# A change to a kernel

A Trainium2 kernel in raw Bass. Each change is traced through the code before it is run; then its result is given, and at the end why.

## The inputs

From the reference program:

~~~python
D_MODEL = 1024
BATCH = 1
SEQ = 256
DEPTH = 1
HG_HEADS = 8
HG_KEY_DIM = 128
HG_VAL_DIM = D_MODEL // HG_HEADS
HG_KEY = HG_HEADS * HG_KEY_DIM
HG_VAL = HG_HEADS * HG_VAL_DIM
HG_CHUNK = 64
SG_GROUPS = 8
SG_GROUP_DIM = 64
SG_WIDTH = SG_GROUPS * SG_GROUP_DIM
SG_CHUNK = 128
FFN_HIDDEN = ((8 * D_MODEL // 3 + 255) // 256) * 256
PLE_DIM = 256
EPS = 1e-6
IN_SPLITS = (HG_KEY, HG_KEY, HG_KEY, HG_VAL, HG_VAL, SG_WIDTH, SG_WIDTH, D_MODEL, D_MODEL)
N_IN = HG_KEY * 3 + HG_VAL * 2 + SG_WIDTH * 2 + D_MODEL * 2
HEAD_DIM_A = 64
N_HEADS_A = 8
WIDTH_A = N_HEADS_A * HEAD_DIM_A
DILATED_BRANCHES = ((128, 1), (512, 4), (2048, 16))
N_HEADS_B = 8
QK_NOPE_DIM = 64
QK_ROPE_DIM = 32
V_HEAD_DIM = 64
QK_HEAD_DIM_B = QK_NOPE_DIM + QK_ROPE_DIM
Q_LORA_RANK = 768
KV_LORA_RANK = 256
WIDTH_B = N_HEADS_B * V_HEAD_DIM
ROPE_THETA = 10000.0
MIX_WIDTH = WIDTH_A + WIDTH_B
D_FF = 4 * D_MODEL
REL_BUCKETS = 32
REL_MAX_DIST = 2048
Q_BLOCK = 128
IN_WIDTH = sum(IN_SPLITS_2)
def setup_inputs(seed=0):
    out = dict(first_inputs(seed))
    for name, value in second_inputs(seed + 1).items():
        if name != "x":
            out[name + "_2"] = value
    return out
def setup_inputs(seed=0):
    import zlib
    import numpy as np
    out = dict(_drawn_inputs(seed))
    spreads = {}
    factors = {'sg_ln_b': 5.306,
     'norm_mix_g_2': 5.322,
     'qnorm_a_g_2': 8.0,
     'knorm_a_g_2': 8.0,
     'cq_norm_g_2': 8.0,
     'ckv_norm_g_2': 8.0,
     'qnorm_b_g_2': 8.0,
     'knorm_b_g_2': 8.0,
     'norm_ffn_g_2': 5.669}
    for name, (base, spread) in spreads.items():
        noise = np.random.default_rng([zlib.crc32(name.encode()), seed]).standard_normal(out[name].shape)
        drawn = base * np.exp(spread * noise) if base else spread * noise
        out[name] = __import__('jax').numpy.asarray(drawn.astype(out[name].dtype))
    for name, factor in factors.items():
        out[name] = (out[name] * factor).astype(out[name].dtype)
    return out
~~~

## The kernel

This version passes the check below. Parts that the changes do not touch are left out, as marked.

~~~python
from contextlib import ExitStack
import numpy as np
import concourse.bass as bass
from concourse import mybir
F32 = mybir.dt.float32
F32R = mybir.dt.float32r
I32 = mybir.dt.int32
ALU = mybir.AluOpType
ACT = mybir.ActivationFunctionType
AX = mybir.AxisListType.X
P = 128
T = 256
D = 1024
DT = D // P
UNIT = 2048
RING = 3
SLOTS = 4
HEADS = 8
FFN = 2816
# ... lines 20 to 25 left out
U_ZI, U_GA, U_ZG, U_GB = 16, 20, 24, 28
U_WB, U_WA, U_WOUT, U_PLE = 32, 34, 38, 42
U_F1 = 43
PAIRS1 = FFN // 256
U_PG = U_F1 + 3 * PAIRS1
U_CQ = U_PG + 4
U_CKV, U_QA, U_KR, U_KA = U_CQ + 3, U_CQ + 4, U_CQ + 6, U_CQ + 7
U_VA, U_UK, U_UQ = U_CQ + 9, U_CQ + 11, U_CQ + 12
U_WO = U_UQ + 3
U_F2 = U_WO + 4
# ... lines 36 to 41 stand in the diff
                  ("ffn_post", 8), ("mix2", 8), ("cq", 6), ("ckv", 2), ("ffn2", 8), ("qa", 1), ("ka", 1),
                  ("qb", 1), ("kb", 1), ("qb_swap", 1), ("kb_swap", 1)):
    PAR[_name] = _at
# ... lines 45 to 71 left out
def fill_counts():
    before, count = [], [0] * RING
# ... lines 74 to 79 left out
SIGNALS = {
    "sq": dict(n1=2, n2=4, n3=4, n4=4, n5=4, n6=4),
    "st": dict(n1=1, o=1, n3=1, n5=1, c=1, n6=1),
    "rx": dict(n1=1, o=1, n3=1, n5=1, c=1, n6=1),
    "bc": dict(n1=1, o=4, n3=1, n5=1, c=1, n6=1),
    "bcs": dict(n1=1, n3=1, n5=1, c=1, n6=1),
    "y": dict(a=2, m=4, c=4),
    "hi": dict(n1=4, a=2, m=4, n3=4, ff=4, n5=4, c=4, n6=4),
    "lo": dict(n1=4, a=2, m=4, n3=4, ff=4, n5=4, c=4, n6=4),
}
FOLDED = ("n1", "n3", "n5", "n6")
NORMS = ("n1", "n3", "n5", "c", "n6")
TOKEN = dict(mo=(2, 0, 1, 7), ff=(3, 4, 5, 6))
# ... lines 93 to 98 stand in the diff
    return (u - U_Q[0]) // 6 * 4 + (u - U_Q[0]) % 6 - 2
def before(kind, stage):
    stages = list(SIGNALS[kind])
# ... lines 102 to 112 left out
def build_blocks(nc, w, xT, pT, par, cst, lvl, sgw, sgb, lnr, rel, oneh, maskb, pos, out):
    scratch = nc.dram_tensor("bias_scratch", [HEADS, 512], F32, kind="Internal").ap()
    ctx = ExitStack()
    with ctx:
        def sb(name, shape, dt=F32):
            return ctx.enter_context(nc.sbuf_tensor(name, shape, dt))
        sems = {}
        def sem(name):
            if name not in sems:
                sems[name] = ctx.enter_context(nc.semaphore(name))
            return sems[name]
        whi = sb("whi", [P, SLOTS, UNIT], F32R)
# ... lines 125 to 132 stand in the diff
        cst_s = sb("cst_s", [P, NCST])
        lvl_s = sb("lvl_s", [P, 7, P], I32)
        lb = sb("lb", [P, 3, 16])
        rx = sb("rx", [P, 2, P])
        bcs = sb("bcs", [P, T])
        nt = sb("nt", [P, 4, 32])
        eps_s = sb("eps_s", [P, 4])
        rtok = sb("rtok", [P, len(NORMS), 4])
        gqk = sb("gqk", [P, 1])
        half_s = sb("half_s", [P, 4])
        nti = sb("nti", [P, 32], I32)
        rs = sb("rs", [P, 32])
        warm = sb("warm", [P, 1])
        ps = [ctx.enter_context(nc.psum_tensor(f"ps{b}", [P, 512], F32)) for b in range(8)]
        def view(at, tiles, inner=T):
            return work[:, at * T:(at + tiles) * T].rearrange("p (n t) -> p n t", t=inner)
        def col(name, k=0, a=0, b=P):
            return par_s[a:b, PAR[name] + k:PAR[name] + k + 1]
        def two(ap):
            return ap.rearrange("p (a t) -> p a t", a=2)
# ... lines 153 to 159 left out
        def alternating(pair, level, first, start=0, tokens=4 * T):
# ... lines 161 to 180 left out
        zi = view(72, 8, D)
        wtile = work[:, 0:P]
        t1 = view(80, 4, 512)
        ga, zg, gb = view(4, 8), view(12, 8), view(20, 8)
        sqo = [view(56, 4), view(52, 4)]
        rxo = view(32, 8, P)
        afull = view(40, 8)
        merged, mtmp = view(48, 8), view(56, 8)
        tmp2 = view(16, 8)
        ytok, ysq, diag = view(0, 8, D), view(8, 8, 512), view(16, 1, P)
        ffsum, ffvar, fffac = nt[:, 0, 0:4], nt[:, 1, 0:2], nt[:, 2, 0:2]
        sq3 = view(24, 8)
        plx = view(56, 8)
        pT_s = view(80, 2)
# ... lines 195 to 200 stand in the diff
        qa, ka = view(8, 4), view(12, 4)
        sqA, kxA = view(16, 8), view(16, 4, 512)
        va, vb = view(24, 4, 512), view(28, 4, 512)
        bcs2, rxc = view(56, 2), view(58, 2, P)
        c8, sqc, yc = view(32, 8), view(48, 8), view(64, 8)
        qb, kb, qsw, sqq, sqk = view(48, 8), view(56, 8), view(64, 8), view(72, 8), view(32, 8)
        kxB = view(32, 6, 96)
# ... lines 208 to 212 left out
        cosk, sink, cosq, sinq = (view(80 + i, 1) for i in range(4))
        kr, krs = view(84, 1), view(85, 1)
# ... lines 215 to 221 left out
        def _(sp):
# ... lines 223 to 229 left out
            for u in range(2, UNITS):
                if u >= SLOTS:
                    sp.wait_ge(sem("unit_used"), u + 1 - SLOTS)
                sp.dma_start(raw[:, u % SLOTS, :], w[stored(u)]).then_inc(sem(f"raw_in{u % SLOTS}"), 16)
# ... lines 234 to 238 left out
        def _(pool):
# ... lines 240 to 253 left out
            def keys_update(g, lv):
# ... lines 255 to 261 left out
                for d in range(2):
                    pair = decay(g, d, lv - 1).rearrange("p (n two) -> p n two", two=2)
                    v = G[g]["K"][d].rearrange("p h (n two w) -> p (h n) two w", two=2, w=half)[:, :, d, :]
                    ins = nc.gpsimd.tensor_tensor(v, v, pair[:, :, 1 - d:2 - d].broadcast_to([P, n, half]), ALU.mult)
# ... lines 266 to 293 left out
            def head_factors(name, a, n, turn=1):
                pool.wait_ge(sem(name + "_eps"), turn)
                nc.gpsimd.tensor_tensor(rh[:, a:a + n], ms[:, a:a + n], half_s[:, 0:1].broadcast_to([P, n]), ALU.pow)\
                    .then_inc(sem(name + "_fac"), 1)
                pool.wait_ge(sem(name + "_fac"), turn)
            def rotate(j):
# ... lines 300 to 304 left out
                nc.gpsimd.tensor_tensor(q_, q_, w_, ALU.add).then_inc(sem("q_rot"), 1)
# ... lines 306 to 315 left out
        def _(act):
            A = nc.scalar.activation
            def split_hi(u):
                slot = u % SLOTS
                act.wait_ge(sem(f"raw_in{slot}"), 16 * (u // SLOTS + (slot > 1)))
                A(whi[:, slot, :], raw[:, slot, :], ACT.Copy).then_inc(sem("hi_ready"), 1)
            def ahead(u):
                if u + RING < UNITS:
                    split_hi(u + RING)
            def filled(u):
                act.wait_ge(sem("unit_used"), u + 1)
# ... lines 327 to 345 left out
            def bc_copy(name):
                act.wait_ge(sem("norm_bc"), before("bc", name) + 1)
                A(bcs[:, :], ps[7][:, T:2 * T], ACT.Copy).then_inc(sem("norm_bcs"), 1)
# ... lines 349 to 353 left out
            def first_hi(u):
                for half in range(2):
                    cols = slice(half * UNIT // 2, (half + 1) * UNIT // 2)
                    act.wait_ge(sem(f"raw_half{2 * u + half}"), 16)
                    A(whi[:, u, cols], raw[:, u, cols], ACT.Copy).then_inc(sem(("first_hi", "hi_ready")[half]), 1)
# ... lines 359 to 383 left out
            def both_ways(g, lv):
# ... lines 385 to 390 left out
                A(kc, alternating(G[g]["K"], lv, 0), ACT.Copy).then_inc(sem("Kc"), 1)
            def hgrn_act(kind, g, lv):
                H = G[g]
                if kind == "level" and lv in (0, 8):
                    act.wait_ge(sem(f"lv_mm{g}"), lv + 1)
                    for s in range(2):
                        cols = (s if lv == 0 else 1 - s) * P
                        A(H["S"][:, s, :, cols:cols + P], ps[3 + 2 * g + s][:, :].rearrange("p (h t) -> p h t", h=4),
                          ACT.Copy).then_inc(sem(f"lv_copy{g}"), 1)
# ... lines 400 to 407 left out
            for u in range(4, 32):
# ... lines 409 to 443 left out
                else:
                    dst, func, m = ((ga, ACT.Sigmoid, u - U_GA) if u < U_ZG else
# ... lines 446 to 449 left out
                if u == 7:
                    act.wait_ge(sem("b_out"), 1)
                    A(xh[:, 16:20, :], bout, ACT.Copy).then_inc(sem("b_hi"), 1)
                if u == U_GB + 1:
                    split_x("a", afull, 8, 2, 1)
            def merged_hi(m):
                act.wait_ge(sem("act_y"), before("y", "m") + m + 1)
                A(xh[:, 2 * m:2 * m + 2, :], merged[:, 2 * m:2 * m + 2, :], ACT.Copy).then_inc(sem("act_hi"), 1)
# ... lines 458 to 467 left out
            A(xh[:, 16:18, :], pT_s, ACT.Copy).then_inc(sem("p_hi"), 1)
# ... lines 469 to 475 left out
            filled(U_WOUT + 3)
            tile_square("mo", 3)
            ahead(U_WOUT + 2)
            for k in range(4):
                act.wait_ge(sem("mo_x"), 2 * k + 2)
                gained_hi("n3", "ffn_pre", 8, k)
# ... lines 482 to 486 left out
            filled(U_PLE)
            for b in range(4):
                A(plx[:, 2 * b:2 * b + 2, :], two(ps[3 + b][:, :]), ACT.Copy).then_inc(sem("ple_copy"), 1)
# ... lines 490 to 495 stand in the diff
            split_hi(U_F1 + RING)
            split_hi(U_F1 + 1 + RING)
            bc_copy("n3")
            silu_pair(0)
# ... lines 500 to 509 stand in the diff
                split_hi(u + 2 + RING)
            for b in range(4):
                if b < 3:
                    act.wait_ge(sem("ff_bank"), b + 1)
                else:
                    filled(U_PG - 1)
                tile_square("ff", b)
            ahead(U_PG - 1)
            for k in range(4):
                act.wait_ge(sem("ff_x"), 2 * k + 2)
                A(xh[:, 2 * k:2 * k + 2, :], x[:, 2 * k:2 * k + 2, :], ACT.Copy).then_inc(sem("act_hi"), 1)
            for m in range(4):
                u = U_PG + m
                filled(u)
# ... lines 524 to 539 left out
            def latents_hi(i):
                k = LATENTS[i]
                act.wait_ge(sem("act_y"), before("y", "c") + i + 1)
                A(xh[:, 2 * k:2 * k + 2, :], yc[:, 2 * k:2 * k + 2, :], ACT.Copy).then_inc(sem("act_hi"), 1)
# ... lines 544 to 550 left out
            act.wait_ge(sem("norm_bc"), before("bc", "c") + 1)
            A(bcs2[:, :, :], two(ps[7][:, :]), ACT.Copy).then_inc(sem("norm_bcs"), 1)
# ... lines 553 to 579 left out
            def softmax_exp(p):
                act.wait_ge(sem("head_max"), p + 1)
                for hh in range(2):
                    for s in range(2):
                        sl = slice(0, P) if s == 0 else slice(P, 384)
                        k = 2 * hh + s
                        A(probs[:, 2 * (p % 2) + hh, sl], probs[:, 2 * (p % 2) + hh, sl], ACT.Exp,
                          bias=smx[:, p % 2, 1, k:k + 1], accum_out=smx[:, p % 2, 2, k:k + 1]).then_inc(sem("head_exp"), 1)
            def probs_copy(p):
                act.wait_ge(sem("head_tr"), p + 1)
                for hh in range(2):
                    A(probsT[:, 2 * (p % 2) + hh, :], ps[5 + hh][:, 0:384], ACT.Copy).then_inc(sem("head_trc"), 1)
            def heads_hi(p):
                act.wait_ge(sem("head_pv"), p + 1)
                A(xh[:, 8 + p, :], ps[7][:, 0:T], ACT.Copy).then_inc(sem("head_mh"), 1)
            def keys_evac(j):
# ... lines 596 to 602 left out
                A(kb[0:64, hs, :], src, ACT.Copy, scale=col("kb", 0, 0, 64)).then_inc(sem("uk_ev"), 1)
            def queries_evac(j):
# ... lines 605 to 613 left out
                A(qb[0:96, hs, :], src, ACT.Copy, scale=col("qb", 0, 0, 96)).then_inc(sem("uq_ev"), 1)
# ... lines 615 to 627 left out
            for i in range(2, 4):
                probs_copy(i - 1)
                softmax_exp(i)
# ... lines 631 to 634 left out
            for i in range(4, 6):
                probs_copy(i - 1)
                softmax_exp(i)
                heads_hi(i - 1)
                ahead(U_UQ + i - 2)
            ahead(U_WO + 1)
# ... lines 641 to 648 stand in the diff
            heads_hi(7)
            for m in range(4):
                act.wait_ge(sem("wo_x"), 4 + m + 1)
                gained_hi("n6", "ffn2", 0, m)
                A(sq3[:, 2 * m:2 * m + 2, :], x[:, 2 * m:2 * m + 2, :], ACT.Square).then_inc(sem("norm_sq"), 1)
# ... lines 654 to 660 stand in the diff
            hidden_hi(0, "hid2", 8, 0)
# ... lines 662 to 669 stand in the diff
        @block.vector
        def _(dve):
            V = nc.vector
            chained = [0]
            def count(ins):
                chained[0] += 1
                ins.then_inc(sem("dve_chain"), 1)
            def link(ins):
                count(ins)
                dve.wait_ge(sem("dve_chain"), chained[0])
            def split_lo(u):
                slot = u % SLOTS
# ... lines 682 to 684 left out
            def ahead(u):
                if u + RING < UNITS:
                    split_lo(u + RING)
# ... lines 688 to 700 left out
            def norm_factors(name, n, w=2):
                dve.wait_ge(sem("norm_stats"), before("st", name) + 1)
                V.tensor_scalar(eps_s[:, 0:w], ps[7][:, 0:w], EPS, None, ALU.add).then_inc(sem("eps_added"), 1)
                dve.wait_ge(sem("rtok"), n + 1)
                V.tensor_copy((rx if w == 2 else rxc)[:, :, :], rtok[:, n, 0:w].unsqueeze(2).broadcast_to([P, w, P])).then_inc(sem("norm_factors"), 1)
            def fold(sq):
                for n in (4, 2, 1):
                    ins = V.tensor_tensor(sq[:, 0:n, :], sq[:, 0:n, :], sq[:, n:2 * n, :], ALU.add)
# ... lines 709 to 711 left out
            def fold_pair(sq, k):
                if k:
                    link(V.tensor_tensor(sq[:, 0:2, :], sq[:, 0:2, :], sq[:, 2 * k:2 * k + 2, :], ALU.add))
                if k == 3:
                    V.tensor_tensor(sq[:, 0, :], sq[:, 0, :], sq[:, 1, :], ALU.add).then_inc(sem("folded"), 1)
            def gained_lo(name, gain, dst, k):
                dve.wait_ge(sem("act_hi"), before("hi", name) + k + 1)
                for t in (2 * k, 2 * k + 1):
                    ins = V.scalar_tensor_tensor(xl[:, dst + t, :], x[:, t, :], col(gain, t), xh[:, dst + t, :].bitcast(F32),
                                                 ALU.mult, ALU.subtract)
                ins.then_inc(sem("act_lo"), 1)
            def factors_by_tile(n):
                return bcs[:, :].unsqueeze(1).broadcast_to([P, n, T])
            def scaled(u, dst):
                dve.wait_ge(sem("unit_used"), u + 1)
                V.tensor_tensor(dst, two(ps[u % RING][:, :]), factors_by_tile(2), ALU.mult).then_inc(sem(f"evac{u % RING}"), 1)
# ... lines 728 to 757 left out
            V.tensor_tensor(sq1[:, 0, :], sq1[:, 0, :], sq1[:, 1, :], ALU.add).then_inc(sem("folded"), 1)
# ... lines 759 to 765 left out
            V.tensor_scalar(lb[:, 2, :], lb[:, 0, :], -1.0, 1.0, ALU.mult, ALU.add).then_inc(sem("lb"), 1)
# ... lines 767 to 775 left out
            for s in range(2):
                link(V.tensor_scalar(zv[:, s, :], zv[:, s, :], mv[:, s, 0:1], rs[:, 8 + s:9 + s], ALU.subtract, ALU.mult))
                link(V.tensor_tensor(zv[:, s, :], zv[:, s, :], lnr_s[:, 0, :], ALU.mult))
                V.tensor_tensor(vn[:, s, :], zv[:, s, :], lnr_s[:, 1, :], ALU.add).then_inc(sem("vn"), 1)
# ... lines 780 to 799 left out
            def hgrn_dve(kind, g, lv):
                H = G[g]
                if kind == "ksum":
                    V.tensor_tensor(H["ksum"], H["K"][0], H["K"][1], ALU.add).then_inc(sem("ksum"), 1)
# ... lines 804 to 821 left out
            for u in range(2, 32):
# ... lines 823 to 869 left out
                if u == U_GB + 1:
                    for h in range(HEADS):
                        if h % 2 == 0:
                            dve.wait_ge(sem("norm_bc"), before("bc", "o") + h // 2 + 1)
# ... lines 874 to 880 left out
                if u == 7:
                    dve.wait_ge(sem("b_hi"), 1)
                    V.tensor_tensor(xl[:, 16:20, :], bout, xh[:, 16:20, :].bitcast(F32), ALU.subtract).then_inc(sem("b_lo"), 1)
            def merged_lo(k):
                dve.wait_ge(sem("act_hi"), before("hi", "m") + k + 1)
                V.tensor_tensor(xl[:, 2 * k:2 * k + 2, :], merged[:, 2 * k:2 * k + 2, :],
                                xh[:, 2 * k:2 * k + 2, :].bitcast(F32), ALU.subtract).then_inc(sem("act_lo"), 1)
            activated(U_GB + 3)
            for n in range(2):
                u = U_WB + n
                dve.wait_ge(sem("unit_used"), u + 1)
                for b in range(2):
                    t = slice(4 * n + 2 * b, 4 * n + 2 * b + 2)
                    V.tensor_tensor(mtmp[:, t, :], gb[:, t, :], two(ps[3 + 2 * n + b][:, :]), ALU.mult).then_inc(sem("gated_b"), 1)
                ahead(u)
            dve.wait_ge(sem("gated_b"), 4)
            for m in range(4):
# ... lines 898 to 902 left out
                V.tensor_tensor(ga[:, t, :], ga[:, t, :], two(ps[u % RING][:, :]), ALU.mult).then_inc(sem(f"evac{u % RING}"), 1)
                evacuated(u)
                V.tensor_tensor(merged[:, t, :], mtmp[:, t, :], ga[:, t, :], ALU.add).then_inc(sem("act_y"), 1)
# ... lines 906 to 914 left out
            def tile_mean(name, t):
                dve.wait_ge(sem("norm_sq"), before("sq", STAGE[name]) + SQUARED[name][2 * t + 1])
                link(V.tensor_tensor(ffvar[:, t:t + 1], ffsum[:, 2 * t:2 * t + 1], ffsum[:, 2 * t + 1:2 * t + 2], ALU.add))
                V.tensor_scalar(ffvar[:, t:t + 1], ffvar[:, t:t + 1], 1.0 / D, EPS, ALU.mult, ALU.add).then_inc(sem(name + "_eps"), 1)
# ... lines 919 to 921 left out
            def tile_residual(name, gain, m):
                if m % 2 == 0:
                    dve.wait_ge(sem(name + "_turned"), m // 2 + 1)
                V.scalar_tensor_tensor(x[:, m, :], ps[TURNED[name][m // 2]][:, (m % 2) * T:(m % 2 + 1) * T], col(gain, m),
                                       x[:, m, :], ALU.mult, ALU.add).then_inc(sem(name + "_x"), 1)
            dve.wait_ge(sem("p_hi"), 1)
            V.tensor_tensor(xl[:, 16:18, :], pT_s, xh[:, 16:18, :].bitcast(F32), ALU.subtract).then_inc(sem("p_lo"), 1)
# ... lines 929 to 946 left out
            for k in range(4):
                dve.wait_ge(sem("norm_sq"), before("sq", "n3") + k + 1)
                fold_pair(sq3, k)
            ahead(U_PLE)
            def gate_scaled(j, u, bank):
                dve.wait_ge(sem("unit_used"), u + 1)
                if not isinstance(j, int) or j >= 1:
                    dve.wait_ge(sem("gated"), j)
                V.tensor_tensor(two(silu), two(ps[bank][:, :]), factors_by_tile(2), ALU.mult).then_inc(sem("gate_r"), 1)
            def hidden(j, slot_h, u_up, bank):
                dve.wait_ge(sem("silu"), j + 1)
                if not isinstance(j, int) or j >= 1:
                    dve.wait_ge(sem("hid_y"), j)
                V.tensor_tensor(two(gated), two(silu), factors_by_tile(2), ALU.mult).then_inc(sem("gated"), 1)
                dve.wait_ge(sem("unit_used"), u_up + 1)
                dve.wait_ge(sem("gated"), j + 1)
# ... lines 963 to 968 stand in the diff
                                xh[:, base + 2 * slot_h:base + 2 * slot_h + 2, :].bitcast(F32), ALU.subtract)\
                    .then_inc(sem(hidden_name + "_lo"), 1)
            norm_factors("n3", 1)
            split_lo(U_F1 + RING)
            dve.wait_ge(sem("norm_bcs"), before("bcs", "n3") + 1)
            gate_scaled(0, U_F1, U_F1 % RING)
            split_lo(U_F1 + 1 + RING)
            hidden(0, 0, U_F1 + 1, (U_F1 + 1) % RING)
# ... lines 977 to 987 stand in the diff
                split_lo(u + 2 + RING)
            def x_lo(k):
                dve.wait_ge(sem("act_hi"), before("hi", "ff") + k + 1)
                V.tensor_tensor(xl[:, 2 * k:2 * k + 2, :], x[:, 2 * k:2 * k + 2, :], xh[:, 2 * k:2 * k + 2, :].bitcast(F32),
# ... lines 992 to 1009 left out
            for m in range(4):
# ... lines 1011 to 1018 left out
                V.tensor_tensor(x[:, 2 * m:2 * m + 2, :], x[:, 2 * m:2 * m + 2, :],
                                two(gtmp), ALU.add).then_inc(sem("pg_x"), 1)
# ... lines 1021 to 1035 left out
            def factor_input(name, src, a, n, width):
                if width:
                    V.tensor_scalar(ms[:, a:a + n], src, float(width), float(width * EPS), ALU.mult, ALU.add).then_inc(sem(name + "_eps"), 1)
                else:
                    V.tensor_scalar(ms[:, a:a + n], src, EPS, None, ALU.add).then_inc(sem(name + "_eps"), 1)
            def logits_row(p):
                dve.wait_ge(sem("head_qk"), p + 1)
                if p >= 2:
                    dve.wait_ge(sem("head_tr"), p - 1)
                if p >= 4:
                    dve.wait_ge(sem("sq_fac"), p - 3)
                for hh in range(2):
                    h = 2 * (p % 4) + hh
                    L = probs[:, 2 * (p % 2) + hh, :]
                    tab = bias_table(h) if p < 4 else mask_table()
                    r0, r1 = (h, 16 + h) if p < 4 else (48 + 4 * (p - 4) + hh, 48 + 4 * (p - 4) + 2 + hh)
                    V.scalar_tensor_tensor(L[:, 0:P], ps[3 + hh][:, 0:P], rh[:, r0:r0 + 1], tab[0], ALU.mult, ALU.add)\
                        .then_inc(sem("head_l"), 1)
                    V.scalar_tensor_tensor(L[:, P:384], ps[3 + hh][:, P:384], rh[:, r1:r1 + 1], tab[1], ALU.mult, ALU.add)\
                        .then_inc(sem("head_l"), 1)
                dve.wait_ge(sem("head_l"), 4 * p + 4)
                L2 = probs[:, 2 * (p % 2):2 * (p % 2) + 2, :]
                m4 = smx[:, p % 2, 0, :].rearrange("p (h s) -> p h s", s=2)
                count(V.reduce_max(m4[:, :, 0], L2[:, :, 0:P], AX))
                link(V.reduce_max(m4[:, :, 1], L2[:, :, P:384], AX))
                V.tensor_scalar(smx[:, p % 2, 1, :], smx[:, p % 2, 0, :], -1.0, None, ALU.mult).then_inc(sem("head_max"), 1)
# ... lines 1062 to 1077 left out
            for m in range(4):
# ... lines 1079 to 1082 left out
                if m >= 2:
                    t = 0 if m == 2 else 6
                    V.tensor_tensor(sqc[:, t, :], sqc[:, t, :], sqc[:, t + 1, :], ALU.add).then_inc(sem("c_folded"), 1)
# ... lines 1086 to 1091 left out
            def latents(i):
                k = LATENTS[i]
                for t in (2 * k, 2 * k + 1):
                    gain = col("cq", t) if t < 6 else col("ckv", t - 6)
                    ins = V.scalar_tensor_tensor(yc[:, t, :], c8[:, t, :], gain, bcs2[:, t // 6, :], ALU.mult, ALU.mult)
# ... lines 1097 to 1135 left out
            link(V.tensor_tensor(a_, a_, c_, ALU.add))
# ... lines 1137 to 1140 left out
            ahead(U_KA)
# ... lines 1142 to 1145 left out
            V.tensor_scalar(sink[64:96, 0, :], sink[64:96, 0, :], col("kb_swap", 0, 64, 96), sgn, ALU.mult, ALU.mult).then_inc(sem("rope"), 1)
            dve.wait_ge(sem("rope"), 1)
            dve.wait_ge(sem("kr_sq"), 1)
# ... lines 1149 to 1154 stand in the diff
            link(V.tensor_scalar(ms2[:, :, 0:8], st2[:, :, 0:8], 64.0, 64.0 * EPS, ALU.mult, ALU.add))
            link(V.tensor_scalar(ms2[:, :, 8:16], st2[:, :, 8:16], EPS, None, ALU.add))
            v, y, f, a = (nt[:, i, :] for i in range(4))
            link(V.tensor_scalar(nti[:, :], v.bitcast(I32), 1, None, ALU.logical_shift_right))
            link(V.tensor_scalar(y.bitcast(I32), nti[:, :], -1.0, 1597463007.0, ALU.mult, ALU.add))
            for it in range(3):
                link(V.tensor_tensor(a, y, y, ALU.mult))
                link(V.scalar_tensor_tensor(rs[:, :], a, -0.5, v, ALU.mult, ALU.mult))
                link(V.scalar_tensor_tensor(f if it == 2 else y, rs[:, :], 1.5, y, ALU.add, ALU.mult))
# ... lines 1164 to 1175 stand in the diff
                src = two(ps[4][:, :])
                hs = slice(2 * j, 2 * j + 2)
                V.tensor_tensor(kb[0:64, hs, :], kb[0:64, hs, :], src[0:64], ALU.mult).then_inc(sem("kb_n"), 1)
# ... lines 1179 to 1184 left out
            def add_wo(m, bank):
                V.tensor_tensor(x[:, 2 * m:2 * m + 2, :], x[:, 2 * m:2 * m + 2, :], two(ps[bank][:, :]), ALU.add)\
                    .then_inc(sem("wo_x"), 1)
            logits_row(0)
# ... lines 1189 to 1212 left out
            logits_row(4)
# ... lines 1214 to 1217 left out
            dve.wait_ge(sem("unit_used"), U_WO + 1)
            add_wo(0, 0)
            add_wo(1, 1)
            queries_factor(2)
            logits_row(5)
# ... lines 1223 to 1241 stand in the diff
                if m % 2 == 0:
                    dve.wait_ge(sem("wo_bank"), m // 2 + 1)
                else:
                    dve.wait_ge(sem("unit_used"), U_WO + 3 + m // 2)
                add_wo(m, bank)
# ... lines 1247 to 1259 stand in the diff
            dve.wait_ge(sem("norm_sq"), before("sq", "n6") + 4)
# ... lines 1261 to 1268 stand in the diff
                    norm_factors("n6", 4)
            dve.wait_ge(sem("norm_bcs"), before("bcs", "n6") + 1)
            link(V.tensor_tensor(bcs[:, :], bcs[:, :], bcs[:, :], ALU.mult))
            dve.wait_ge(sem("wo_x"), 8)
            for b in range(4):
# ... lines 1274 to 1277 left out
                link(V.tensor_tensor(tmp2[:, 2 * b:2 * b + 2, :], two(ps[3 + b][:, :]), factors_by_tile(2), ALU.mult))
                V.tensor_tensor(x[:, 2 * b:2 * b + 2, :], x[:, 2 * b:2 * b + 2, :], tmp2[:, 2 * b:2 * b + 2, :],
                                ALU.add).then_inc(sem("out_ready"), 1)
        @block.tensor
        def _(pe):
            mm = nc.tensor.matmul
            def mm3(out, slot, at, tile, start, stop, width=P, skip=False):
                hi = whi[:, slot, at:at + width]
                mm(out, hi, xh[:, tile, :], start=start, stop=False, skip_group_check=skip)
                mm(out, hi, xl[:, tile, :], start=False, stop=False, skip_group_check=skip)
                return mm(out, wlo[:, slot, at:at + width], xh[:, tile, :], start=False, stop=stop, skip_group_check=skip)
# ... lines 1289 to 1293 left out
            def used(ins):
                ins.then_inc(sem("unit_used"), 1)
# ... lines 1296 to 1326 left out
            def token_major(u0, base, x_name=None, between=None, inside=None, beside=None):
                for n in range(2):
# ... lines 1329 to 1333 left out
                    for s in range(2):
                        o = ps[(u0 + s) % RING][:, :]
                        for k in range(4):
# ... lines 1337 to 1341 left out
                            first, end = n == 0 and k == 0, n == 1 and k == 3
# ... lines 1343 to 1364 left out
            def norm_bc(name):
                pe.wait_ge(sem("norm_factors"), before("rx", name) + 1)
                for s in range(2):
                    last = mm(ps[7][:, T + s * P:T + (s + 1) * P], rx[:, s, :], ident, start=True, stop=True)
                last.then_inc(sem("norm_bc"), 1)
# ... lines 1370 to 1406 left out
            def hgrn_pe(kind, g, lv):
                H = G[g]
                if kind == "level":
                    banks = (ps[3 + 2 * g], ps[4 + 2 * g])
# ... lines 1411 to 1459 left out
            def heads_bc():
                pe.wait_ge(sem("norm_factors"), before("rx", "o") + 1)
                for h in range(HEADS):
# ... lines 1463 to 1465 left out
                    if h % 2:
                        last.then_inc(sem("norm_bc"), 1)
# ... lines 1468 to 1559 left out
            def last_down(slot, base, signal):
                for b in range(4):
                    for m in (2 * b, 2 * b + 1):
                        for kk in range(2):
                            last = mm3(ps[3 + b][:, (m % 2) * T:(m % 2 + 1) * T], slot, (8 * kk + m) * P, base + kk,
# ... lines 1565 to 1567 left out
                    else:
                        used(last)
            def down(slot, base, first):
                for kk in range(2):
                    for m in range(DT):
                        start = first and kk == 0 and m % 2 == 0
# ... lines 1574 to 1585 stand in the diff
            norm_stats("n3", sq3)
# ... lines 1587 to 1601 stand in the diff
                    pe.wait_ge(sem("ple_copy"), 4)
                for kk in range(2):
                    for b in range(4):
                        last = token_down("ff", (u + 2) % SLOTS, 2 * ((j - 1) % 2), b, kk, first and kk == 0, False)
                used(last)
            for j in range(1, PAIRS1):
                ffn1_step(j, U_F1 + 3 * j - 1)
            arrived(U_PG - 1)
            pe.wait_ge(sem("hid_lo"), PAIRS1)
            for b in range(4):
                for kk in range(2):
                    last = token_down("ff", (U_PG - 1) % SLOTS, 2 * ((PAIRS1 - 1) % 2), b, kk, False, kk == 1)
# ... lines 1614 to 1646 left out
            def latent_bc():
# ... lines 1648 to 1650 left out
                last.then_inc(sem("norm_bc"), 1)
# ... lines 1652 to 1722 left out
            def turn(p):
                pe.wait_ge(sem("head_p"), 4 * p + 4)
                if p:
                    pe.wait_ge(sem("head_trc"), 2 * p)
                for hh in range(2):
                    for c in range(3):
                        last = nc.tensor.transpose(ps[5 + hh][:, c * P:(c + 1) * P],
                                                   probs[:, 2 * (p % 2) + hh, c * P:(c + 1) * P], ident)
                last.then_inc(sem("head_tr"), 1)
# ... lines 1732 to 1832 left out
            for n in range(2):
                banks = ((0, 1), (2, 0))[n]
# ... lines 1835 to 1844 left out
                if n == 0:
                    wo_part(n, 1, range(4), banks)
                wo_part(n, 2, range(4), banks)
                used(wo_part(n, 3, range(4), banks))
                queries_stats(2 + n)
                qk(5 + n)
                turn(4 + n)
# ... lines 1852 to 1854 left out
            pe.wait_ge(sem("wo_x"), 4)
            wo_part(3, 0, (0, 1), (0, 3))
# ... lines 1857 to 1865 stand in the diff
            wo_part(2, 2, range(4), (1, 2))
            pv(7)
            wo_part(3, 2, range(4), (0, 3))
            wo_part(2, 3, (0, 1), (1, 2)).then_inc(sem("wo_bank"), 1)
            used(wo_part(2, 3, (2, 3), (1, 2)))
            wo_part(3, 3, (0, 1), (0, 3)).then_inc(sem("wo_bank"), 1)
            used(wo_part(3, 3, (2, 3), (0, 3)))
            pe.wait_ge(sem("head_trc"), 16)
# ... lines 1874 to 1880 stand in the diff
            for j in range(1, PAIRS2):
                ffn2_step(j, U_F2 + 2 * j - 1)
                if j == PAIRS2 - 3:
                    norm_stats("n6", sq3)
                if j == PAIRS2 - 2:
                    norm_bc("n6")
            arrived(UNITS - 1)
            pe.wait_ge(sem("hid2_lo"), PAIRS2)
            last_down((UNITS - 1) % SLOTS, 8 + 2 * ((PAIRS2 - 1) % 3), "out_bank")
# ... lines 1890 to 1995 left out
~~~

## The check

Each version is built for the chip and then run in the instruction-level simulator with its race detector on. The run must end, and the outputs must be finite and agree with the reference within bounds. A version can fail by a data race, a semaphore race, a deadlock, NaN or inf, wrong values, a read of memory that it has not written, or a refusal by the build. The simulator fills memory that was never written with NaN and refuses most reads of bytes that still belong to an earlier tile.

## Change 1, to the kernel above

~~~diff
--- before.py
+++ after.py
@@ -36,6 +36,9 @@
 PAIRS2 = FFN2 // 256
 UNITS = U_F2 + 2 * PAIRS2
 KEYS_BANK = (U_UQ + 2) % RING
+WIDE1 = range(2, PAIRS1)
+WIDE2 = [j for j in range(1, PAIRS2) if j != PAIRS2 - 2]
+GATE_BANKS, UP_BANKS = (0, 1), (2, 7)
 PAR = {}
 _at = 0
 for _name, _n in (("mix_pre", 8), ("gamma", 16), ("hg_norm", 8), ("mix_post", 8), ("ffn_pre", 8),
@@ -93,6 +96,14 @@
 STAGE = dict(mo="n2", ff="n4")
 SQUARED = dict(mo=(1, 3, 2, 4), ff=(1, 2, 3, 4))
 TURNED = dict(mo=(1, 2, 0, 7), ff=(3, 4, 7, 0))
+def wide_units():
+    units = []
+    for j in WIDE1:
+        units += [(U_F1 + 3 * j - 1, GATE_BANKS), (U_F1 + 3 * j, UP_BANKS)]
+    for j in WIDE2:
+        units.append((U_F2 + 2 * j - 1, (UP_BANKS, GATE_BANKS)[j % 2]))
+    return {u: (i, banks) for i, (u, banks) in enumerate(units)}
+WIDE = wide_units()
 def z_index(u):
     return u - U_ZU if u < U_ZI else u - U_ZU - 4
 def k_index(u):
@@ -125,8 +136,8 @@
         with nc.sbuf_tensor("raw", [P, SLOTS, UNIT], F32) as raw:
             pass
         wlo = sb("wlo", [P, SLOTS, UNIT], F32R)
-        xh = sb("xh", [P, 20, T], F32R)
-        xl = sb("xl", [P, 20, T], F32R)
+        xx = sb("xx", [P, 20, 2, T], F32R)
+        xh, xl = xx[:, :, 0, :], xx[:, :, 1, :]
         x = sb("x", [P, DT, T])
         work = sb("work", [P, 88 * T])
         par_s = sb("par_s", [P, NPAR])
@@ -195,6 +206,7 @@
         silu = work[:, 72 * T:74 * T]
         hid = [view(74, 2), view(76, 2), view(78, 2)]
         gated = work[:, 32 * T:34 * T]
+        lows = [view(34, 2), view(36, 2)]
         sgate = view(74, 4, 512)
         gtmp = work[:, 78 * T:80 * T]
         bias = view(0, 8)
@@ -490,6 +502,13 @@
             def silu_pair(j):
                 act.wait_ge(sem("gate_r"), j + 1)
                 A(silu, silu, ACT.Silu).then_inc(sem("silu"), 1)
+            def low_copy(u, m, dst):
+                n, banks = WIDE[u]
+                if m == 0:
+                    act.wait_ge(sem("wide_tile"), n + 1)
+                else:
+                    filled(u)
+                A(dst[:, m, :], ps[banks[m]][:, T:2 * T], ACT.Copy).then_inc(sem("low_copy"), 1)
             def hidden_hi(j, hidden_name, tile, slot_h):
                 act.wait_ge(sem(hidden_name + "_y"), j + 1)
                 A(xh[:, tile:tile + 2, :], hid[slot_h], ACT.Copy).then_inc(sem(hidden_name + "_hi"), 1)
@@ -500,10 +519,18 @@
             hidden_hi(0, "hid", 0, 0)
             for j in range(1, PAIRS1):
                 u = U_F1 + 3 * j - 1
+                wide = j in WIDE1
+                if wide:
+                    low_copy(u, 0, lows[0])
                 split_hi(u + RING)
+                if wide:
+                    low_copy(u, 1, lows[0])
+                    low_copy(u + 1, 0, lows[1])
                 silu_pair(j)
                 if j < PAIRS1 - 1:
                     split_hi(u + 1 + RING)
+                if wide:
+                    low_copy(u + 1, 1, lows[1])
                 hidden_hi(j, "hid", 2 * (j % 2), j % 2)
                 if j == PAIRS1 - 1:
                     split_hi(u + 1 + RING)
@@ -641,8 +668,8 @@
             probs_copy(5)
             heads_hi(5)
             softmax_exp(6)
+            softmax_exp(7)
             probs_copy(6)
-            softmax_exp(7)
             heads_hi(6)
             ahead(U_WO + 2)
             probs_copy(7)
@@ -654,7 +681,7 @@
             ahead(U_WO + 3)
             def relu_pair(j, u, bank):
                 act.wait_ge(sem("unit_used"), u + 1)
-                if not isinstance(j, int) or j >= 1:
+                if j >= 1:
                     act.wait_ge(sem("hid2_y"), j)
                 A(silu, ps[bank][:, :], ACT.Relu).then_inc(sem("relu"), 1)
             relu_pair(0, U_F2, 5)
@@ -662,8 +689,13 @@
             split_hi(U_F2 + RING)
             for j in range(1, PAIRS2):
                 u = U_F2 + 2 * j - 1
-                ahead(u)
-                relu_pair(j, u, u % RING)
+                if j in WIDE2:
+                    low_copy(u, 0, lows[j % 2])
+                    ahead(u)
+                    low_copy(u, 1, lows[j % 2])
+                else:
+                    ahead(u)
+                    relu_pair(j, u, UP_BANKS[0])
                 hidden_hi(j, "hid2", 8 + 2 * (j % 3), j % 3)
                 ahead(u + 1)
             bc_copy("n6")
@@ -963,6 +995,26 @@
                 if not isinstance(j, int) or j >= 1:
                     dve.wait_ge(sem("hid_lo"), j)
                 V.tensor_tensor(hid[slot_h], two(gated), two(ps[bank][:, :]), ALU.mult).then_inc(sem("hid_y"), 1)
+            def low_added(u, m, out, low):
+                n, banks = WIDE[u]
+                dve.wait_ge(sem("low_copy"), 2 * n + m + 1)
+                return V.tensor_tensor(out[:, m, :], ps[banks[m]][:, 0:T], low[:, m, :], ALU.add)
+            def gate_wide(j, u):
+                dve.wait_ge(sem("gated"), j)
+                count(low_added(u, 0, two(silu), lows[0]))
+                link(low_added(u, 1, two(silu), lows[0]))
+                V.tensor_tensor(two(silu), two(silu), factors_by_tile(2), ALU.mult).then_inc(sem("gate_r"), 1)
+            def up_wide(j, u, m):
+                if m == 0:
+                    dve.wait_ge(sem("silu"), j + 1)
+                    dve.wait_ge(sem("hid_y"), j)
+                    V.tensor_tensor(two(gated), two(silu), factors_by_tile(2), ALU.mult).then_inc(sem("gated"), 1)
+                count(low_added(u, m, lows[1], lows[1]))
+            def hidden_wide(j, slot_h):
+                dve.wait_ge(sem("gated"), j + 1)
+                dve.wait_ge(sem("dve_chain"), chained[0])
+                dve.wait_ge(sem("hid_lo"), j)
+                V.tensor_tensor(hid[slot_h], two(gated), lows[1], ALU.mult).then_inc(sem("hid_y"), 1)
             def hidden_lo(j, slot_h, hidden_name, base):
                 dve.wait_ge(sem(hidden_name + "_hi"), j + 1)
                 V.tensor_tensor(xl[:, base + 2 * slot_h:base + 2 * slot_h + 2, :], hid[slot_h],
@@ -977,11 +1029,21 @@
             hidden_lo(0, 0, "hid", 0)
             for j in range(1, PAIRS1):
                 u = U_F1 + 3 * j - 1
-                gate_scaled(j, u, u % RING)
+                wide = j in WIDE1
+                if wide:
+                    gate_wide(j, u)
+                else:
+                    gate_scaled(j, u, u % RING)
                 split_lo(u + RING)
+                if wide:
+                    up_wide(j, u + 1, 0)
                 if j < PAIRS1 - 1:
                     split_lo(u + 1 + RING)
-                hidden(j, j % 2, u + 1, (u + 1) % RING)
+                if wide:
+                    up_wide(j, u + 1, 1)
+                    hidden_wide(j, j % 2)
+                else:
+                    hidden(j, j % 2, u + 1, (u + 1) % RING)
                 hidden_lo(j, j % 2, "hid", 0)
                 if j == PAIRS1 - 1:
                     split_lo(u + 1 + RING)
@@ -1149,6 +1211,7 @@
             link(V.scalar_tensor_tensor(k_, k_, col("kb", 0, 64, 96), cosk[64:96, 0, :], ALU.mult, ALU.mult))
             link(V.tensor_tensor(s_, s_, sink[64:96, 0, :], ALU.mult))
             link(V.tensor_tensor(k_, k_, s_, ALU.add))
+            ahead(U_KA + 1)
             dve.wait_ge(sem("sa_stats"), 1)
             st2 = ps[7][:, 0:32].rearrange("p (s h) -> p s h", s=2)
             ms2 = ms[:, 0:32].rearrange("p (s h) -> p s h", s=2)
@@ -1164,12 +1227,11 @@
             V.tensor_copy(kxA.rearrange("p s (h w) -> p s h w", h=HEADS),
                           rh[:, 0:32].rearrange("p (s h) -> p s h", s=2)[:, :, 8:16].unsqueeze(3).broadcast_to([P, 2, HEADS, 64]))\
                 .then_inc(sem("sa_kx"), 1)
-            ahead(U_KA + 1)
+            ahead(U_VA)
             for b in range(2):
                 dve.wait_ge(sem("sa_bc"), b + 1)
                 V.scalar_tensor_tensor(ka[:, 2 * b:2 * b + 2, :], ka[:, 2 * b:2 * b + 2, :], gqk[:, 0:1],
                                        two(ps[3 + b][:, :]), ALU.mult, ALU.mult).then_inc(sem("ka_n"), 1)
-            ahead(U_VA)
             dve.wait_ge(sem("bias_in"), 16)
             def keys_norm(j):
                 dve.wait_ge(sem("sk_bc"), j + 1)
@@ -1223,19 +1285,18 @@
             normalise(5)
             heads_lo(4)
             keys_norm(3)
+            ahead(U_WO)
             dve.wait_ge(sem("unit_used"), U_WO + 2)
             add_wo(2, 2)
             add_wo(3, 0)
-            ahead(U_WO)
             queries_factor(3)
             logits_row(6)
             heads_lo(5)
+            logits_row(7)
             normalise(6)
-            logits_row(7)
-            ahead(U_WO + 1)
             normalise(7)
             heads_lo(6)
-            ahead(U_WO + 2)
+            ahead(U_WO + 1)
             heads_lo(7)
             dve.wait_ge(sem("wo_x"), 4)
             for m, bank in enumerate((1, 2, 0, 3)):
@@ -1247,13 +1308,20 @@
                 if m:
                     gained_lo("n6", "ffn2", 0, m - 1)
             gained_lo("n6", "ffn2", 0, 3)
+            ahead(U_WO + 2)
             ahead(U_WO + 3)
             def relu_square(j, slot_h, slot):
-                dve.wait_ge(sem("relu"), j + 1)
-                if not isinstance(j, int) or j >= 1:
+                dve.wait_ge(sem("relu"), 1 if j == 0 else 2)
+                if j >= 1:
                     dve.wait_ge(sem("hid2_lo"), j)
                 V.tensor_tensor(hid[slot_h], two(silu),
                                 two(ps[slot][:, :]), ALU.mult).then_inc(sem("hid2_y"), 1)
+            def square_wide(j, u, slot_h):
+                dve.wait_ge(sem("hid2_y"), j)
+                count(low_added(u, 0, two(silu), lows[j % 2]))
+                link(low_added(u, 1, two(silu), lows[j % 2]))
+                dve.wait_ge(sem("hid2_lo"), j)
+                V.scalar_tensor_tensor(hid[slot_h], two(silu), 0.0, two(silu), ALU.max, ALU.mult).then_inc(sem("hid2_y"), 1)
             relu_square(0, 0, 5)
             hidden_lo(0, 0, "hid2", 8)
             split_lo(U_F2 + RING)
@@ -1261,8 +1329,12 @@
             fold(sq3)
             for j in range(1, PAIRS2):
                 u0 = U_F2 + 2 * j - 1
-                ahead(u0)
-                relu_square(j, j % 3, u0 % RING)
+                if j in WIDE2:
+                    square_wide(j, u0, j % 3)
+                    ahead(u0)
+                else:
+                    ahead(u0)
+                    relu_square(j, j % 3, UP_BANKS[0])
                 hidden_lo(j, j % 3, "hid2", 8)
                 ahead(u0 + 1)
                 if j == PAIRS2 - 3:
@@ -1574,12 +1646,23 @@
                         last = mm3(ps[3 + m // 2][:, (m % 2) * T:(m % 2 + 1) * T], slot, (8 * kk + m) * P, base + kk,
                                    start, False, skip=True)
                 return last
-            def pair_tiles(u, base, between=None):
+            def pair_tiles(u, base, between=None, bank=None):
+                bank = u % RING if bank is None else bank
                 for m in range(2):
                     if between and m:
                         between()
                     for k in range(8):
-                        last = mm3(ps[u % RING][:, m * T:(m + 1) * T], u % SLOTS, (8 * m + k) * P, base + k, k == 0, k == 7)
+                        last = mm3(ps[bank][:, m * T:(m + 1) * T], u % SLOTS, (8 * m + k) * P, base + k, k == 0, k == 7)
+                return last
+            def wide_tiles(u, base):
+                for m in range(2):
+                    o = ps[WIDE[u][1][m]]
+                    for k in range(8):
+                        w = slice((8 * m + k) * P, (8 * m + k + 1) * P)
+                        mm(o[:, :], whi[:, u % SLOTS, w], xx[:, base + k, :, :], start=k == 0, stop=False)
+                        last = mm(o[:, 0:T], wlo[:, u % SLOTS, w], xh[:, base + k, :], start=False, stop=k == 7)
+                    if m == 0:
+                        last.then_inc(sem("wide_tile"), 1)
                 return last
             first_unit(U_F1, 8, "n3")
             two_tiles(U_F1 + 1, 8)
@@ -1587,15 +1670,18 @@
             def ffn1_step(j, u):
                 first = j == 1
                 pe.wait_ge(sem("lo_ready"), u + 1)
-                if not first:
+                if j in WIDE1:
                     pe.wait_ge(sem("gate_r"), j)
-                used(pair_tiles(u, 8, between=(lambda: norm_bc("n3")) if first else None))
+                    pe.wait_ge(sem("hid_y"), j)
+                    used(wide_tiles(u, 8))
+                else:
+                    used(pair_tiles(u, 8, between=lambda: norm_bc("n3")))
                 pe.wait_ge(sem("lo_ready"), u + 2)
-                if first:
+                if j in WIDE1:
+                    used(wide_tiles(u + 1, 8))
+                else:
                     pe.wait_ge(sem("gate_r"), 1)
-                else:
-                    pe.wait_ge(sem("hid_y"), j)
-                used(pair_tiles(u + 1, 8))
+                    used(pair_tiles(u + 1, 8))
                 pe.wait_ge(sem("lo_ready"), u + 3)
                 pe.wait_ge(sem("hid_lo"), j)
                 if first:
@@ -1857,9 +1943,9 @@
             qk(7)
             wo_part(2, 1, range(4), (1, 2))
             wo_part(3, 1, (0, 1), (0, 3))
-            turn(6)
             pe.wait_ge(sem("head_l"), 32)
             wo_part(3, 0, (2, 3), (0, 3))
+            turn(6)
             wo_part(3, 1, (2, 3), (0, 3))
             pv(6)
             turn(7)
@@ -1874,7 +1960,13 @@
             first_unit(U_F2, 0, "n6", 5)
             def ffn2_step(j, u):
                 pe.wait_ge(sem("lo_ready"), u + 1)
-                used(pair_tiles(u, 0))
+                if j in WIDE2:
+                    if j > 1:
+                        pe.wait_ge(sem("hid2_y"), j - 1)
+                    used(wide_tiles(u, 0))
+                else:
+                    pe.wait_ge(sem("hid2_y"), j - 1)
+                    used(pair_tiles(u, 0, bank=UP_BANKS[0]))
                 pe.wait_ge(sem("lo_ready"), u + 2)
                 pe.wait_ge(sem("hid2_lo"), j)
                 used(down((u + 1) % SLOTS, 8 + 2 * ((j - 1) % 3), j == 1))
~~~

### Trace

1. Hunks in order.
   - Constants: `WIDE1` = 2..10, `WIDE2` without `PAIRS2 - 2`, gate banks (0,1), up banks (2,7), and the `WIDE` index.
   - `xh` and `xl` become interleaved views of one `xx` [P,20,2,T].
   - `lows` is added at work tiles 34..37.
   - ACT: `low_copy`, the FFN1 loop, attention order of exp 7 and copy 6, `relu_pair`, the FFN2 loop.
   - DVE: `low_added`, `gate_wide`, `up_wide`, `hidden_wide`, `square_wide`, both FFN loops; `ahead` calls moved in attention; `logits_row(7)` before `normalise(6)`.
   - PE: `wide_tiles`, `ffn1_step`, `turn(6)` moved, `ffn2_step`. New semaphores are `wide_tile` and `low_copy`.

2. Layout. The old pair held 2*20*256 fp32 elements per partition and `xx` holds the same, so there is no growth. `xx[:, base + k, :, :]` is 512 contiguous elements, xh then xl. Single-tile reads stay contiguous; pair writes such as `xh[:, 2*k:2*k+2, :]` step 512, within the partition. The names are now APs; printed uses only slice and bitcast them. Uses in omitted lines are not visible.

3. Arithmetic of `wide_tiles`. Does the split product equal `mm3`? `whi` times (xh|xl) fills 0:256 and 256:512; `wlo` times xh adds into 0:256. `low_added` sums the halves, giving the same three terms. The output is 512 fp32, one bank, which the Trainium skill (PSUM) allows. At k=0, `start` clears the bank's bits and the 512-wide write sets every column, so the narrower `start=False` write accumulates. The stop is carried by the 256-wide matmul; the chip gives `last_mm` no effect, and the printed lines do not show how the group check treats it. That leaves a small residual risk.

4. FFN1 first trips, with `U_F1`=43. Pair 0 uses banks 1 and 2; pair 1 (u=45) uses banks 0 and 1. Pair 2 has u=48, banks 0,1, after `gate_r`>=2 and `hid_y`>=2: gate 1 (bank 0) and up 1 (bank 1) have been read. Unit 49 writes banks 2 and 7. Bank 2 was read by `hidden(0)`, covered by `hid_y`. Is bank 7 still in use by norm n3? `bc_copy("n3")` read it, and `gate_scaled(0)` waited on `norm_bcs` before `gate_r`. Closed. For pair 3, u=51, `hid_y`>=3 covers all four banks of pair 2. Pair 10 has the same form.

5. Can ACT and DVE, or PE and ACT, meet in a bank? `low_copy(u,0)` waits `wide_tile`>=n+1, after the last matmul of the first bank; PE is then in the other bank. `low_copy(u,1)` waits `filled(u)`. DVE waits `low_copy`>=2n+m+1, so its read of 0:T follows ACT's read of T:2T. For unit 48, n=0 gives 1 and 2; unit 49, n=1, gives 3 and 4; ACT issues in that order. No overlap.

6. Reuse of SBUF. Could ACT overwrite `lows[0]` before DVE reads it? ACT waits on `wide_tile`, PE waited on `gate_r`>=j and `hid_y`>=j, and both follow the DVE reads of pair j-1. `lows[1]` closes through `hid_y` likewise. `gate_wide` waits `gated`>=j before rewriting `silu`; its two adds are counted and the link waits for both before the multiply. `up_wide` waits `silu` and `hid_y` before `gated`; `hidden_wide` waits `gated` and the whole chain. The required same-engine waits, named by the Trainium skill for VectorE read-after-write, are present.

7. Who else owns tiles 34..37? `sq3` ends at 32, `gated` is 32..33, `plx` 56..63, `hid` 74..79. `rxo` is earlier; `c8`, `sqk` and `kxB` lie between the FFNs. FFN2's first `low_copy` follows `wide_tile` on PE, behind the attention matmuls and `first_unit`. Views in omitted lines cannot be checked.

8. FFN1 liveness. At j=2 ACT runs copy(48,0), split_hi(51), copy(48,1), copy(49,0), silu, split_hi(52), copy(49,1). Copy(49,0) needs PE on unit 49, whose low half was split in the previous trip. DVE runs gate, split_lo(51), up 0, split_lo(52), up 1, hidden. Up 0 needs copy(49,0), already ahead of silu; split_lo(52) needs split_hi(52), behind silu, whose `gate_r` was given. Unit 52's DMA needs unit 48 used, unit 51's needs 47. No cycle. At j=10 the last split remains after hidden on both engines.

9. FFN2 banks. Pair 0 is in bank 5. Pair 1 takes (0,1) without a `hid2_y` wait: are the wo sums still being read? The n6 high parts wait `wo_x` up to 8, so all adds precede the complete low parts; the body of `first_unit`, which should consume those, is omitted. Pair 2 takes (2,7) after `hid2_y`>=1. For j=3, `hid2_y`>=2 covers pair 1 in banks 0,1 and `lows[1]`. With `PAIRS2`=16 from `D_FF`, pair 12 is the last in bank 7; step 13's down waits `hid2_lo`>=13, so `norm_stats("n6")` comes after its readers. Pair 14 uses bank 2 after `hid2_y`>=13, leaving bank 7 for n6. Pair 15 uses banks 0,1 after `hid2_y`>=14, so pair 13 is done.

10. FFN2 values and counts. `square_wide` forms max(s,0)*s, the squared relu, after the link. `relu` is incremented only for pairs 0 and 14, hence waits 1 and 2. ACT's pair 14 waits `hid2_y`>=14 before writing `silu`; pair 15 waits 15. `split_hi(u+3)` needs unit u-1 used, the preceding down, so its new position between two copies makes no cycle.

11. Attention order. `logits_row(7)` needs `head_qk`>=8, `head_tr`>=6 and `sq_fac`>=4; none needs `turn(6)`. PE waits `head_l`>=32 before `turn(6)`, and `normalise(6)` follows logits 7. `softmax_exp(7)` needs `head_max`>=8 only; then copy 6 needs `turn(6)`, and `pv(6)` follows. Row 7's `probs` slot was released by `turn(5)`. Bank 3 is overwritten only after `head_l`>=32. No cycle.

12. Moved splits. `ahead(U_WO)` needs ACT's split of `U_WO+3`, in its i=5 trip after `heads_hi(4)`, which DVE's `heads_lo(4)` already needed. `ahead(U_WO+2)` now follows gained n6 but precedes step 1, which needs it. `ahead(U_KA + 1)` and `ahead(U_VA)` precede `sa_stats` and `sa_bc` waits; the matching ACT lines are omitted, and the printed unit dependencies (U_KA and U_KA+1 used) show no cycle.

13. Weighing. The riskiest new access is the PE write of bank 7 as an up bank beside the norm uses; `hid_y`, `norm_bcs` and, in FFN2, `hid2_lo`>=13 close it. No printed line yields a fault; the residue is the group check and omitted ACT order. The forecast is a pass.

Verdict before the run: it passes the check (chance of passing: 79 in 100).

### Result

The version passed the check. It also gave the right result on a Trainium2 chip.

## Why change 1 passed

A near version failed with a data race:

~~~text
PsumBankConflict: PSUM bank conflict (core 0): PE WRITE(ps0) and the earlier Activation READ(ps0) both use PSUM bank 0, partitions 0-31, and nothing orders them: the earlier instruction is Activation instruction #506 and engine PE is only synchronized with Activation instructions through #505.
Prior Instruction I-1380 : ACT Activation wait:S[wide_tile]>=31 out=[dt.float32@work_set+9216:[[22528, 128], [1, 256]]] in=[dt.float32@ps0_set+256:[[512, 128], [1, 256]], 0, 1, 0] func=ActivationFunctionType.Copy  update:S[low_copy]++1
[cut]
~~~

From that version to this one:

~~~diff
--- before.py
+++ after.py
@@ -696,5 +696,5 @@
                 else:
                     ahead(u)
-                    relu_pair(j, u, u % RING)
+                    relu_pair(j, u, UP_BANKS[0])
                 hidden_hi(j, "hid2", 8 + 2 * (j % 3), j % 3)
                 ahead(u + 1)
@@ -1335,5 +1335,5 @@
                 else:
                     ahead(u0)
-                    relu_square(j, j % 3, u0 % RING)
+                    relu_square(j, j % 3, UP_BANKS[0])
                 hidden_lo(j, j % 3, "hid2", 8)
                 ahead(u0 + 1)
@@ -1647,10 +1647,11 @@
                                    start, False, skip=True)
                 return last
-            def pair_tiles(u, base, between=None):
+            def pair_tiles(u, base, between=None, bank=None):
+                bank = u % RING if bank is None else bank
                 for m in range(2):
                     if between and m:
                         between()
                     for k in range(8):
-                        last = mm3(ps[u % RING][:, m * T:(m + 1) * T], u % SLOTS, (8 * m + k) * P, base + k, k == 0, k == 7)
+                        last = mm3(ps[bank][:, m * T:(m + 1) * T], u % SLOTS, (8 * m + k) * P, base + k, k == 0, k == 7)
                 return last
             def wide_tiles(u, base):
@@ -1966,5 +1967,5 @@
                 else:
                     pe.wait_ge(sem("hid2_y"), j - 1)
-                    used(pair_tiles(u, 0))
+                    used(pair_tiles(u, 0, bank=UP_BANKS[0]))
                 pe.wait_ge(sem("lo_ready"), u + 2)
                 pe.wait_ge(sem("hid2_lo"), j)
~~~

The place easiest to break is the one narrow pair inside the wide FFN2 loop, `PAIRS2 - 2`. Taking `PAIRS2` as 16, as the trace does (`FFN2` is left out), this is pair 14, unit 99+27=126.

In the near version `pair_tiles(u, 0)` used `ps[u % RING]`, and 126 % 3 = 0. Pair 13 is wide and odd, so it holds `GATE_BANKS`, (0, 1). PE waits only `hid2_y` >= 13 before pair 14, which covers pairs 0 to 12 and leaves pair 13 unread.

The message matches: `wide_tile` >= 31 is index 30, that is 18 FFN1 entries plus the thirteenth FFN2 entry, pair 13. The output at `work_set+9216` is tile 36, `lows[1]`, and the source is `ps0`. The part shown gives the PE write only as a write of `ps0`, without its instruction; likely it is the first matmuls of unit 126.

Here `bank=UP_BANKS[0]` moves pair 14 to bank 2, and `relu_pair` and `relu_square` read the same bank. Bank 2 was last used by pair 12, whose readers `hid2_y` >= 13 covers. Pair 15 returns to banks 0 and 1 only after `hid2_y` >= 14, which covers pair 13.

The rule, from the message and the Trainium skill's PSUM page: engines sharing a bank and quadrant must be ordered.

The trace in hindsight. Step 9 decided it: "Pair 14 uses bank 2 after `hid2_y`>=13" and pair 15 after 14. Both recount correctly. It did not say that pair 12 was the previous user of bank 2, nor test what `u % RING` would give, and step 13 ranked bank 7 as the riskiest place instead.

The FFN1 indices, the `low_copy` counts and the split units recount as stated.

Steps 2, 7, 9 and 12 rested partly on left-out lines, and `PAIRS2`=16 on a constant not printed; the near message's index 30 fits it. The pass settles the doubts about the stop on the narrower matmul, the hidden uses of `xh`, `xl` and tiles 34 to 37, and the moved ACT and DVE splits.

To carry over. When a loop rotates PSUM bank pairs but one trip takes a different path, compute that trip's bank by number and check that its wait covers the bank's latest readers. Make sure its writer and readers on every engine use the same bank.
